# A change to a kernel

A Trainium2 kernel in raw Bass. Each change is traced through the code before it is run; then its result is given, and at the end why.

## The inputs

From the reference program:

~~~python
D_MODEL = 1024
BATCH = 1
SEQ = 128
DEPTH = 2
DEC_BATCH = 1
DEC_SEQ = 256
PAST_LEN = 128
GRID_W = 64
MOD_CHUNKS = 6
EPS = 1e-6
POOL_WIDTH = D_MODEL // 2
POOL_GROUPS = 4
POOL_GROUP_W = POOL_WIDTH // POOL_GROUPS
POOL_WINDOWS = (2, 4, 8, 16)
N_Q_HEADS = 8
N_KV_HEADS = 2
GQA_GROUP = N_Q_HEADS // N_KV_HEADS
HEAD_DIM = 64
ATTN_WIDTH = N_Q_HEADS * HEAD_DIM
KV_WIDTH = N_KV_HEADS * HEAD_DIM
WINDOW = 128
BLOCK = 128
ROPE_BASE = 10000.0
ATTN_SCALE = HEAD_DIM ** -0.5
SSD_HEADS = 16
SSD_HEADDIM = 64
SSD_INNER = SSD_HEADS * SSD_HEADDIM
SSD_GROUPS = 2
HEADS_PER_GROUP = SSD_HEADS // SSD_GROUPS
D_STATE = 128
CONV_W = 5
CHUNK = 128
CONV_CH = SSD_INNER + 2 * SSD_GROUPS * D_STATE
N_BRANCH = 3
D_FF = 4 * D_MODEL
IN_SIZES = (POOL_WIDTH, ATTN_WIDTH, KV_WIDTH, KV_WIDTH, SSD_INNER, CONV_CH, 2 * SSD_HEADS, N_BRANCH * D_MODEL)
IN_COLS = sum(IN_SIZES)
kernel_name = "hybrid_pool_swa_ssd_prefix_dit_step"
~~~

The reference program's inputs, by name, type and shape:

~~~text
x_prompt: float32 [1, 128, 1024]
x_sample: float32 [1, 256, 1024]
cache_k: float32 [1, 2, 128, 2, 64]
cache_v: float32 [1, 2, 128, 2, 64]
state_ssd: float32 [1, 2, 2, 16, 64, 128]
c: float32 [1, 1024]
c_ctx: float32 [1024]
w_mod: float32 [2, 1024, 6144]
b_mod: float32 [2, 6144]
norm1_g: float32 [2, 1024]
norm2_g: float32 [2, 1024]
w_in: float32 [2, 1024, 6944]
pool_w: float32 [2, 4, 128, 128]
pool_scale: float32 [2, 512]
w_pool_o: float32 [2, 512, 1024]
q_norm_g: float32 [2, 64]
k_norm_g: float32 [2, 64]
attn_sink: float32 [2, 8]
w_attn_o: float32 [2, 512, 1024]
conv_w: float32 [2, 5, 1536]
conv_b: float32 [2, 1536]
dt_bias: float32 [2, 2, 16]
a_log: float32 [2, 2, 16]
d_skip: float32 [2, 16]
ssd_norm_g: float32 [2, 1024]
w_ssd_o: float32 [2, 1024, 1024]
w_out: float32 [2, 1024, 1024]
w_mlp1: float32 [2, 1024, 4096]
w_mlp2: float32 [2, 4096, 1024]
~~~

## The kernel

This version passes the check below. Parts that the changes do not touch are left out, as marked.

~~~python
from contextlib import ExitStack
import numpy as np
import concourse.bass as bass
from concourse import mybir
F32 = mybir.dt.float32
F32R = mybir.dt.float32r
ALU = mybir.AluOpType
ACT = mybir.ActivationFunctionType
AX_X = mybir.AxisListType.X
P = 128
D = 1024
KT = D // P
DEPTH = 2
CTX = 128
LAT = 256
T = CTX + LAT
TT = T // P
EPS = 1e-6
HD = 64
NQ, NKV = 8, 2
NQK = NQ + NKV
# ... lines 22 to 27 left out
INNER = 1024
DFF = 4096
C_POOL, C_Q, C_K, C_Z = 0, 512, 1024, 1280
C_XBC = C_Z + INNER
# ... lines 32 to 36 left out
CPW = 2 + CTX + 2 + LAT + 2
CVW = CTX + 2 + LAT
PPW = 8 + CTX + 8 + LAT + 8
SEG = ((0, CTX), (CTX, T))
# ... lines 41 to 49 stand in the diff
    def run(l, name, n, first=0):
        return [(l, name, i) for i in range(first, first + n)]
    out = []
# ... lines 53 to 66 stand in the diff
        for i in range(64):
            out += run(l, "mlp", 1, i) + [mods[n] for n in NEXT_MOD.get(i, ()) if mods]
# ... lines 69 to 83 left out
def tile_banks():
    banks, used = {}, {0: None, 1: None, 2: None, 3: None}
    lru = [0, 1, 2, 3]
    def claim(tile, among=(0, 1, 2, 3)):
        b = next(x for x in lru if x in among)
        lru.remove(b)
        lru.append(b)
        banks[tile] = (b, used[b])
        used[b] = tile
    free = (0, 1, 2, 3)
# ... lines 94 to 100 stand in the diff
                for t in range(TT):
                    claim((l, name, t), free)
        elif name == "z":
# ... lines 104 to 106 left out
        elif name[0:3] == "mod":
            if l == 0 and i == 0:
                claim((l, name, 0), (3,))
        elif name in ("poa", "pob", "aoa", "aob"):
            for m in range(2):
                claim((l, name, 2 * i + m), free)
# ... lines 113 to 121 stand in the diff
GATED = {"poa": 0, "pob": 1, "aoa": 2, "aob": 3, "so": 4}
CONST = {}
# ... lines 124 to 128 left out
CONST_COLS = _c
def constants():
# ... lines 131 to 143 left out
    rope = np.zeros((P, 2, 2, HD), np.float32)
    for t in range(2):
        pos = t * P + r
        for half, at in enumerate((pos // GRID_W, pos % GRID_W)):
# ... lines 148 to 165 left out
def backbone_step(nc, consts, x_prompt, x_sample, cache_k, cache_v, state_ssd, c, c_ctx, w_mod, b_mod, norm1_g,
# ... lines 167 to 171 left out
    w_mod_r, w_in_r, w_po_r, w_ao_r = rows(w_mod), rows(w_in), rows(w_pool_o), rows(w_attn_o)
# ... lines 173 to 189 left out
    with ExitStack() as ctx:
        def sb(name, shape, dt=F32):
            return ctx.enter_context(nc.sbuf_tensor(name, shape, dt))
# ... lines 193 to 195 left out
        def sem(name):
            return ctx.enter_context(nc.semaphore(name))
# ... lines 198 to 204 left out
        (ahi_all, ahi), (alo_all, alo) = rows_of("ahi"), rows_of("alo")
# ... lines 206 to 218 left out
        tb = sb("tb", [P, 4, 392])
# ... lines 220 to 224 left out
        kvc = sb("kvc", [P, 2, P])
# ... lines 226 to 231 left out
        bank = [ctx.enter_context(nc.psum_tensor(f"bank{i}", [P, 512], F32)) for i in range(4)]
        seg_ps = ctx.enter_context(nc.psum_tensor("seg_ps", [P, 2, 512], F32))
        y_ps = ctx.enter_context(nc.psum_tensor("y_ps", [P, 2, 512], F32))
        aux = y_ps[:, 1, :]
        ybank = y_ps[:, 0, :]
# ... lines 237 to 239 left out
        ident, upper, lower, ones = const("ident"), const("upper"), const("lower"), const("ones")
        rope = const("rope").rearrange("p (t s d) -> p t s d", t=2, s=2)
        edge = const("edge").rearrange("p (g e i) -> p g e i", g=4, e=2)
        comb, eps = const("comb"), const("eps")
# ... lines 244 to 250 stand in the diff
        merged = arena_g[:, 4 * T:].rearrange("p (k t) -> p k t", k=KT)
        val = arena_g[:, 0:TT * P].rearrange("p (t n) -> p t n", t=TT)
        qk = arena_g[:, TT * P:TT * P + 1920].rearrange("p (t n) -> p t n", t=TT)
        rtmp = arena_g[:, 2304:4224].rearrange("p (t n) -> p t n", t=TT)
# ... lines 255 to 259 left out
        qT = arena_s[:, 0:1536].rearrange("p (h t) -> p h t", h=4)
        kT = arena_s[:, 1536:2560].rearrange("p (h t) -> p h t", h=2)
        prob = arena_s[:, 2560:3328].rearrange("p (h t) -> p h t", h=2)
        kdup = arena_s[:, 2560:3584].rearrange("p (n c) -> p n c", n=4)
# ... lines 264 to 266 left out
        cpad = arena_s[:, 6544:6544 + 2 * CPW].rearrange("p (j t) -> p j t", j=2)
# ... lines 268 to 282 left out
        dtb, alog, dskip = bcast[:, 136:168], bcast[:, 168:200], bcast[:, 200:216]
        (dtr, dtv, dta, dte, dtw, dtl, dtm, dtd, dtf, adt, acs, eac, etot, wdec) = [dts[:, i] for i in range(14)]
# ... lines 285 to 287 left out
        ssq = small[:, 32:62]
        rsq = small[:, 64:94]
# ... lines 290 to 292 left out
        const_loaded, x_loaded, param_loaded, column_loaded = (sem("const_loaded"), sem("x_loaded"), sem("param_loaded"),
# ... lines 294 to 296 left out
        xtrans, pads_zeroed = sem("xtrans"), sem("pads_zeroed")
        ptrans, pcol_ready = sem("ptrans"), sem("pcol_ready")
        sq_ready, sq_used, sq_summed = sem("sq_ready"), sem("sq_used"), sem("sq_summed")
# ... lines 300 to 307 stand in the diff
        sadd_ready = sem("sadd_ready")
        pT_done, pT_ready, pv_done, attn_hi, attn_ready = (sem("pT_done"), sem("pT_ready"), sem("pv_done"),
                                                           sem("attn_hi"), sem("attn_ready"))
        cpad_ready, conv_ready, silu_ready, xtm_done, xtm_ready = (sem("cpad_ready"), sem("conv_ready"),
                                                   sem("silu_ready"), sem("xtm_done"), sem("xtm_ready"))
# ... lines 313 to 316 left out
        dt_step, dt_act, adt_ready, cum_done, acs_ready, rem_ready, decay_ready, wdec_ready = (
            sem("dt_step"), sem("dt_act"), sem("adt_ready"), sem("cum_done"), sem("acs_ready"), sem("rem_ready"),
# ... lines 319 to 330 left out
        scaled_ready, relu_ready, hid_hi, hid_ready = sem("scaled_ready"), sem("relu_ready"), sem("hid_hi"), sem("hid_ready")
# ... lines 332 to 338 stand in the diff
        def step_end(l, name, i, m=None):
            u = UNIT[l, name, i]
            return STEP_ENDS[u] if m is None else STEP_ENDS[u] - STEPS_OF.get(name, 2) + m + 1
# ... lines 342 to 368 left out
        def tm_cols(i):
            return slice(i * P, (i + 1) * P)
        CV = ((0, P), (CTX + 2, CTX + 2 + P), (CTX + 2 + P, CVW))
        @block.sync
        def _(sp):
# ... lines 374 to 387 left out
            def tall(l, name, i, w, k0, c0):
                issue(l, name, i, w[k0:k0 + 512, c0:c0 + 256], 256)
# ... lines 390 to 419 left out
            for l in range(DEPTH):
                for i in range(32 - MOD_GAP, 32 if l else 0):
                    mod(l, "mod2", i)
                def first_mod2(name, i):
                    for n in FIRST_MOD2.get((name, i), ()) if l == 0 else ():
                        mod(0, "mod2", n)
                for kq in range(4):
                    u = UNIT[l, "kvd", kq]
                    sp.wait_ge(gemm_step, STEP_ENDS[u - RAW])
                    dst = raw[u % RAW].rearrange("p (k n) -> p k n", k=2)
                    src = w_in_r[l * D + kq * 256:l * D + kq * 256 + 256, :].rearrange("(k p) n -> p k n", p=P)
                    sp.dma_start(dst[:, :, 0:256], src[:, :, C_K:C_K + 256]).then_inc(raw_loaded[u % RAW], 16)
# ... lines 432 to 445 stand in the diff
                    w = w_po_r if name[0] == "p" else w_ao_r
                    tall(l, name, i, w, l * 512, (512 if name[2] == "b" else 0) + i * 256)
# ... lines 448 to 452 left out
                def store_states(g):
                    for e in range(2):
                        sp.wait_ge(state_staged, (l * 2 + g) * 2 + e + 1)
                        a = (l * 2 + e) * 1024 + g * 512
# ... lines 457 to 475 stand in the diff
                        sp.wait_ge(state_out, (l * 2 + 1) * 32)
# ... lines 477 to 494 left out
                for j in range(64):
                    q, b, kh = j // 16, (j % 8) // 2, j % 2
# ... lines 497 to 509 left out
        def _(pe):
# ... lines 511 to 523 left out
            for l in range(DEPTH):
                def claim(tile):
                    b, before = BANKS[tile]
                    if before is not None:
                        signal, value = freed(before)
                        pe.wait_ge(signal, value)
                    return bank[b]
# ... lines 531 to 533 left out
                def gemm_cm(name, i, hi, lo, k0, first, last, cols=T):
                    uh, ul = (w.rearrange("p (k n) -> p k n", k=4) for w in halves(UNIT[l, name, i]))
                    for m in range(2):
                        tile = (l, name, 2 * i + m if first and last else i - i % 2 + m)
                        dst = (claim(tile) if first else bank[BANKS[tile][0]])[:, 0:cols]
                        for k in range(4):
                            nc.tensor.matmul(dst, uh[:, k, tm_cols(m)], hi[k0 + k], start=first and k == 0, stop=False)
                            nc.tensor.matmul(dst, uh[:, k, tm_cols(m)], lo[k0 + k], start=False, stop=False)
                            ins = nc.tensor.matmul(dst, ul[:, k, tm_cols(m)], hi[k0 + k], start=False, stop=last and k == 3)
                        ins.then_inc(gemm_step, 1)
# ... lines 544 to 570 left out
                def mod_columns(of, part):
                    n, at = ((4, 384), (8, 416))[part]
                    pe.wait_ge(modrow_ready, of * 2 + part + 1)
                    for j in range(4):
                        ins = nc.tensor.matmul(aux[:, at + 2 * n * j:at + 2 * n * (j + 1)], modrow[:, tm_cols(j)],
                                               comb[:, 0:2 * n], start=True, stop=True, skip_group_check=True)
                    ins.then_inc(modcol_done, 1)
# ... lines 578 to 603 left out
                def first_mod2(name, i):
                    for n in FIRST_MOD2.get((name, i), ()) if l == 0 else ():
                        gemm_mod(0, "mod2", n)
# ... lines 607 to 613 left out
                def x_transposes(j):
                    pe.wait_ge(silu_ready, l * 12 + j + 1)
                    if j >= 2:
                        pe.wait_ge(xtm_ready, l * 10 + j - 1)
                    src = tb[:, 2 + j % 2, 0:CVW] if j < 8 else bc_cm[:, j - 8, :]
# ... lines 619 to 649 stand in the diff
                    a, b = (384, 512) if t == 0 else (0, 384)
# ... lines 651 to 662 left out
                def prob_transposes(i):
                    t, hp = pairs[i]
# ... lines 665 to 671 left out
                def pv(i):
                    t, hp = pairs[i]
# ... lines 674 to 681 left out
                def pool_mix(g):
                    pe.wait_ge(pooled_ready, l * 4 + g + 1)
                    dst = claim((l, "pmix", g))
                    nc.tensor.matmul(dst[:, 0:CTX], pw[:, g, :], pu[:, g, 8:8 + CTX], start=True, stop=True,
                                     skip_group_check=True)
                    nc.tensor.matmul(dst[:, CTX:T], pw[:, g, :], pu[:, g, 16 + CTX:16 + T], start=True,
                                     stop=True, skip_group_check=True).then_inc(pmix_done, 1)
                fillers = [(name, i) for name, n in POOL_FILL + SSD_FILL for i in range(n)]
                filled = [0]
                def fill(n=1):
                    for _ in range(n):
                        name, i = fillers[filled[0]]
                        filled[0] += 1
                        if name in GATES:
                            gemm_cm(name, i, ahi, alo, 4 * (i % 2), i % 2 == 0, i % 2 == 1)
                            continue
                        if name == "poa" and i == 0:
                            pe.wait_ge(pmix_ready, l * 4 + 4)
                        if name == "aoa" and i == 0:
# ... lines 701 to 706 stand in the diff
                    prob_transposes(i)
# ... lines 708 to 718 stand in the diff
                for i in range(6):
                    ins = nc.tensor.matmul(seg_ps[:, i // 4, tm_cols(i % 4)], adt_slots[:, tm_cols(i)], tri[i % 2], start=True, stop=True,
# ... lines 721 to 877 left out
        def _(act):
# ... lines 879 to 900 left out
            for l in range(DEPTH):
                convw, convb, n1col, n2col, pscol, ssdcol, bmcol = columns(l)
                def ahead(name, i):
                    weights_to(split_end(l, name, i))
# ... lines 905 to 916 left out
                def h_rows(k_range):
                    for k in k_range:
                        act.wait_ge(t_ready, l * KT + k + 1)
                        for v, (a, b) in enumerate(SEG):
                            ins = nc.scalar.activation(ahi[k][:, a:b], tb[:, 2 + k % 2, a:b], ACT.Identity,
                                                       bias=modcs[:, l, k, v:v + 1], scale=coefs[:, l, 0, k, v:v + 1])
# ... lines 923 to 927 left out
                def mod_rows(of, part):
                    name = ("mod1", "mod2")[part]
                    done(name, (15, 31)[part], of=of)
                    if of == 0 and part == 1:
                        act.wait_ge(pooled_ready, 4)
                    if of * 2 + part:
                        act.wait_ge(modcol_done, of * 2 + part)
                    src = seg_ps[:, part, :] if of else bank[BANKS[of, name, 0][0]][:]
                    nc.scalar.copy(modrow, src).then_inc(modrow_ready, 1)
# ... lines 937 to 955 left out
                for t in range(TT):
                    done("kvd", 3, t)
                    src = bank[BANKS[l, "kvd", t][0]]
# ... lines 959 to 969 stand in the diff
                    for m in range(2):
                        j = 2 * b + m
                        done("xbc", 2 * b + 1, m)
                        if j >= 2:
                            act.wait_ge(conv_ready, l * 12 + j - 1)
# ... lines 975 to 980 stand in the diff
                        dst = tb[:, 2 + j % 2, 0:CVW] if j < 8 else bc_cm[:, j - 8, :]
                        nc.scalar.activation(dst, tb[:, 2 + j % 2, 0:CVW], ACT.Silu).then_inc(silu_ready, 1)
                def x_copies(b):
                    for j in (2 * b, 2 * b + 1):
                        act.wait_ge(xtm_done, l * 10 + j + 1)
# ... lines 986 to 1001 stand in the diff
                        g = 2 * b + m
# ... lines 1003 to 1025 stand in the diff
                    act.wait_ge(nbias_ready, l * 12 + i + 1)
                    if i:
# ... lines 1028 to 1032 left out
                    nc.scalar.activation(sexp, sadd, ACT.Exp).then_inc(sexp_ready, 1)
                def attn_round(i):
                    t, hp = i // 4, i % 4
                    act.wait_ge(pv_done, l * 12 + i + 1)
                    nc.scalar.copy(bhi[4 + hp][:, tm_cols(t)], ybank[:, 384:512]).then_inc(attn_hi, 1)
                def pool_round(g):
                    act.wait_ge(pmix_done, l * 4 + g + 1)
                    src = bank[BANKS[l, "pmix", g][0]]
                    nc.scalar.activation(bhi[g][:, :], src[:, 0:T], ACT.Copy, scale=pscol[:, g:g + 1]).then_inc(pmix_hi, 1)
# ... lines 1042 to 1061 left out
                def fill(n=1):
                    for _ in range(n):
                        name, i = filler[filled[0]]
                        filled[0] += 1
# ... lines 1066 to 1071 stand in the diff
                    fill()
                    act.wait_ge(pT_done, l * 12 + i + 1)
# ... lines 1074 to 1084 stand in the diff
                nc.scalar.copy(acs_hi, acsT).then_inc(acsT_ready, 1)
                nc.scalar.activation(acs_part, acsT, ACT.Copy, scale=full_part).then_inc(acsT_ready, 1)
                act.wait_ge(cum_done, l + 1)
                nc.scalar.copy(acs, aux[:, 0:96]).then_inc(acs_ready, 1)
                nc.scalar.activation(eac, aux[:, 0:96], ACT.Exp).then_inc(acs_ready, 1)
                nc.scalar.activation(etot, aux[:, 96:192], ACT.Exp).then_inc(acs_ready, 1)
                act.wait_ge(rem_ready, l + 1)
                nc.scalar.activation(wdec, dtm, ACT.Exp).then_inc(decay_ready, 1)
                def seg_exp(g, i):
# ... lines 1094 to 1098 left out
                    nc.scalar.activation(rows, seg_ps[:].rearrange("p b n -> p (b n)"), ACT.Relu, scale=-1.0).then_inc(seg_taken, 1)
# ... lines 1100 to 1201 left out
        def _(dve):
# ... lines 1203 to 1207 left out
            def link(ins):
                linked[0] += 1
                ins.then_inc(dve_link, 1)
                dve.wait_ge(dve_link, linked[0])
# ... lines 1212 to 1221 left out
            for l in range(DEPTH):
                convw, convb, n1col, n2col, pscol, ssdcol, bmcol = columns(l)
                modc, coef = modcs[:, l], coefs[:, l]
                def ahead(name, i):
                    weights_to(split_end(l, name, i))
                def done(name, i, m=None):
                    dve.wait_ge(gemm_step, step_end(l, name, i, m))
                def norm_rows():
# ... lines 1230 to 1236 left out
                    for k in range(KT):
                        dve.wait_ge(h_hi, l * 2 * KT + k + 1)
                        row = tb[:, 2 + k % 2, :]
# ... lines 1240 to 1256 left out
                def modulation(of, part):
# ... lines 1258 to 1263 left out
                    nc.vector.tensor_tensor(modcs[:, of, a:b, :].rearrange("p (n j) v -> p n j v", j=4),
# ... lines 1265 to 1267 left out
                        .then_inc(modc_ready, 1)
                    dve.wait_ge(modc_ready, of * 2 + part + 1)
# ... lines 1270 to 1279 left out
                for a, b in ((0, 2), (2 + CTX, 4 + CTX), (4 + T, 6 + T)):
                    nc.vector.memset(cpad[:, :, a:b], 0.0).then_inc(pads_zeroed, 1)
                for a, b in ((0, 8), (8 + CTX, 16 + CTX), (16 + T, 24 + T)):
                    nc.vector.memset(pu[:, :, a:b], 0.0).then_inc(pads_zeroed, 1)
# ... lines 1284 to 1311 stand in the diff
                    for t in range(TT):
                        link(nc.vector.tensor_tensor(qkh[:, t], qkh[:, t], rsq[:, 10 * t:10 * t + 10].unsqueeze(2)
                                                     .to_broadcast([P, NQK, HD]), ALU.mult))
# ... lines 1315 to 1318 left out
                    ins.then_inc(qkn_ready, 1)
                    dve.wait_ge(qkn_ready, l + 1)
                def qk_rope():
# ... lines 1322 to 1334 stand in the diff
                    dve.wait_ge(dt_step, l * 3 + 1)
                    nc.vector.scalar_tensor_tensor(dta, dtv, -1.0, dtv, ALU.mult, ALU.max).then_inc(dt_step, 1)
                    dve.wait_ge(dt_act, l * 3 + 1)
                    nc.vector.tensor_scalar(dtw, dte, 1.0, None, ALU.add).then_inc(dt_step, 1)
                    dve.wait_ge(dt_step, l * 3 + 3)
# ... lines 1340 to 1342 left out
                    dve.wait_ge(dt_act, l * 3 + 3)
                    link(nc.vector.tensor_tensor(dtl, dtl, dtd, ALU.mult))
                    link(nc.vector.tensor_tensor(dtl, dtl, dtm, ALU.add))
# ... lines 1346 to 1362 stand in the diff
                    dve.wait_ge(scores_ready, l * 12 + i + 1)
                    link(nc.vector.tensor_reduce(nmax, seg_ps[:, :, 0:n], AX_X, ALU.max, negate=True))
                    nc.vector.scalar_tensor_tensor(nbias, nmax, SCALE, nsink[:, 2 * hp:2 * hp + 2], ALU.mult, ALU.min)\
                        .then_inc(nbias_ready, 1)
                    dve.wait_ge(nbias_ready, l * 12 + i + 1)
                    nc.vector.tensor_tensor(sadd, nbias, sink[:, 2 * hp:2 * hp + 2], ALU.add).then_inc(sadd_ready, 1)
# ... lines 1369 to 1376 left out
                def attn_rest(i):
                    t, hp = i // 4, i % 4
# ... lines 1379 to 1381 left out
                def pooled(g):
                    dve.wait_ge(pwin_ready, l * 4 + g + 1)
                    a, b = 8, 16 + T
                    nc.vector.scalar_tensor_tensor(pu[:, g, a:b], pwin[:, g % 2, a:b], 1.0 / WINDOWS[g], pu[:, g, a:b],
                                                   ALU.mult, ALU.subtract).then_inc(pooled_ready, 1)
                def pool_rest(g):
                    dve.wait_ge(pmix_hi, l * 4 + g + 1)
                    nc.vector.scalar_tensor_tensor(blo[g][:, :], bank[BANKS[l, "pmix", g][0]][:, 0:T], pscol[:, g:g + 1],
                                                   bhi[g][:, :].bitcast(F32), ALU.mult, ALU.subtract).then_inc(pmix_ready, 1)
# ... lines 1391 to 1396 left out
                def fill(n=1):
                    for _ in range(n):
# ... lines 1399 to 1403 left out
                        half, attn = name[2] == "b", name[0] == "a"
                        for m in range(2):
# ... lines 1406 to 1408 left out
                            gated(k, at, (l, name, 2 * i + m), mtmp if attn else merged[:, k, :], gate[k % 4] if attn else merged[:, k, :])
# ... lines 1410 to 1431 stand in the diff
                dve.wait_ge(rows_ready, l * 2 + 1)
                nc.vector.tensor_scalar(acs_row, acs_row.bitcast(F32), keep_row, unit_row, ALU.mult, ALU.add).then_inc(rows_ready, 1)
                dve.wait_ge(acs_ready, l * 3 + 3)
                nc.vector.tensor_tensor(dtm, aux[:, 96:192], acs, ALU.subtract).then_inc(rem_ready, 1)
                dve.wait_ge(decay_ready, l + 1)
                nc.vector.tensor_tensor(wdec, wdec, dta, ALU.mult).then_inc(wdec_ready, 1)
# ... lines 1438 to 1552 left out
                for q in range(4):
                    for b in range(4):
# ... lines 1555 to 1563 left out
                        for m in range(2):
                            k = 2 * b + m
                            row = tb[:, 2 + m, 0:T]
# ... lines 1567 to 1581 left out
        def _(pool):
            pool_links = [0]
            def link(ins):
                pool_links[0] += 1
                ins.then_inc(pool_link, 1)
                pool.wait_ge(pool_link, pool_links[0])
            def square_sum(of, norm):
                for n in range(1, SUMMED):
                    pool.wait_ge(sq_ready, (of * 2 + norm) * KT + n + 1)
                    if n > 1:
                        pool.wait_ge(sq_summed, (of * 2 + norm - 1) * (SUMMED - 1) + n - 1)
# ... lines 1593 to 1610 stand in the diff
                        pool.wait_ge(pooled_ready, l * 4 + g)
                    u = pu[:, g, :]
                    link(nc.gpsimd.tensor_tensor(pwin[:, 0, 1:PPW], u[:, 0:PPW - 1], u[:, 1:PPW], ALU.add))
# ... lines 1614 to 1623 left out
                    ins.then_inc(pwin_ready, 1)
# ... lines 1625 to 1678 left out
def kernel(**inputs):
# ... lines 1680 to 1683 left out
    args.append(nc.dram_tensor("consts_dram", (P, CONST_COLS), F32, kind="ExternalInput").ap())
    for name in _INS:
        a = np.ascontiguousarray(inputs[name])
        arrays[f"in_{name}_dram"] = a
        args.append(nc.dram_tensor(f"in_{name}_dram", a.shape, mybir.dt.from_np(a.dtype), kind="ExternalInput").ap())
    for i, shape in enumerate(_OUTS):
        args.append(nc.dram_tensor(f"out_{i}_dram", shape, F32, kind="ExternalOutput").ap())
# ... lines 1691 to 1693 left out
~~~

## The check

Each version is built for the chip and then run in the instruction-level simulator with its race detector on. The run must end, and the outputs must be finite and agree with the reference within bounds. A version can fail by a data race, a semaphore race, a deadlock, NaN or inf, wrong values, a read of memory that it has not written, or a refusal by the build. The simulator fills memory that was never written with NaN and refuses most reads of bytes that still belong to an earlier tile.

## Change 1, to the kernel above

~~~diff
--- before.py
+++ after.py
@@ -41,9 +41,12 @@
 STEPS_OF = {"mod1": 1, "mod2": 1, "kvd": 3, "q": 3, "z": 3}
 POOL_FILL = (("gpa", 4), ("gpb", 4), ("poa", 2), ("pob", 2))
 SSD_FILL = (("gaa", 4), ("aoa", 2), ("gab", 4), ("aob", 2), ("gsa", 4))
-SSD_SLOTS = ((2, 1, 1, 0, 1, 0, 1, 0, 0, 1, 0, 1, 0), (1, 1, 1, 1, 1, 0, 1, 0, 0, 1, 0, 1, 0))
+SSD_SLOTS = ((1, 1, 1, 0, 1, 0, 1, 0, 0, 1, 0, 1, 0), (1, 1, 1, 1, 1, 0, 1, 0, 0, 1, 0, 1, 0))
 MOD_GAP = 4
-FIRST_MOD2 = {("xbc", 3): range(0, 4), ("xbc", 7): range(4, 8), ("xbc", 11): range(8, 12), ("pool", 3): range(12, 16),
+IN_ORDER = [("xbc", 0), ("xbc", 1), ("pool", 0), ("pool", 1), ("xbc", 2), ("xbc", 3), ("pool", 2), ("pool", 3)]
+IN_ORDER += [("xbc", i) for i in range(4, 12)]
+MIX_ROUND = 2
+FIRST_MOD2 = {("pool", 1): range(0, 4), ("pool", 3): range(4, 8), ("xbc", 7): range(8, 12), ("xbc", 11): range(12, 16),
               **{("round", i): range(16 + 2 * i, 18 + 2 * i) for i in range(8)}}
 NEXT_MOD = {6 * n + 5: range(MOD_GAP + 4 * n, MOD_GAP + 4 * n + 4) for n in range(10)}
 def unit_order():
@@ -53,14 +56,14 @@
     for l in range(DEPTH):
         out += run(0, "mod1", 16) if l == 0 else run(l, "mod2", MOD_GAP, 32 - MOD_GAP)
         out += run(l, "kvd", 4) + run(l, "q", 4)
-        for u in run(l, "xbc", 12) + run(l, "pool", 4):
-            out += [u] + [(0, "mod2", n) for n in FIRST_MOD2.get(u[1:], ()) if l == 0]
-        fill = [u for name, n in POOL_FILL for u in run(l, name, n)]
+        for name, i in IN_ORDER:
+            out += [(l, name, i)] + [(0, "mod2", n) for n in FIRST_MOD2.get((name, i), ()) if l == 0]
+        fill = [u for name, n in POOL_FILL + SSD_FILL for u in run(l, name, n)]
+        out.append(fill[0])
         for i in range(12):
-            out.append(fill[i])
+            out.append(fill[i + 1])
             out += [(0, "mod2", n) for n in FIRST_MOD2.get(("round", i), ()) if l == 0]
-        for name, n in SSD_FILL:
-            out += run(l, name, n)
+        out += fill[13:]
         out += run(l, "z", 8) + run(l, "gsb", 4) + run(l, "so", 8) + run(l, "wo", 8)
         mods = run(l + 1, "mod1", 16) + run(l + 1, "mod2", 32 - MOD_GAP) if l + 1 < DEPTH else []
         out += mods[0:MOD_GAP]
@@ -94,7 +97,7 @@
     for l, name, i in ORDER:
         if (l, name, i) == (0, "xbc", 0):
             free = (0, 1, 2)
-        if (l, name, i) == (0, "gaa", 0):
+        if (l, name, i) == (0, "poa", 1):
             free = (0, 1, 2, 3)
         if name in ("kvd", "q"):
             if i == 0:
@@ -113,9 +116,9 @@
         elif i % 2 == 0:
             for m in range(2):
                 claim((l, name, i + m), free)
-        if name == "gpa" or name == "gpb":
-            if name == "gpb" and i in (0, 1, 2, 3):
-                claim((l, "pmix", i), free)
+        fill = [(name, i) for name, n in POOL_FILL for i in range(n)]
+        if (name, i) in fill and 0 <= fill.index((name, i)) - MIX_ROUND - 1 < 4:
+            claim((l, "pmix", fill.index((name, i)) - MIX_ROUND - 1), free)
     return banks
 BANKS = tile_banks()
 GATES = {"gpa": 0, "gpb": 1, "gaa": 2, "gab": 3, "gsa": 4, "gsb": 5}
@@ -244,7 +247,7 @@
         hi_part, full_part, keep_row, unit_row, keep_col, unit_col = (const("slot")[:, i:i + 1] for i in range(6))
         own_head = const("slot")[:, 6:10]
         tri = (upper, lower)
-        qkT_at = (seg_ps[:, 0, :], seg_ps[:, 1, :], ybank, aux, seg_ps[:, 0, :])
+        qkT_at = (ybank, aux, ybank, aux, ybank)
         crow = arena_s[0:16, 0:P]
         modrow = arena_s[:, 4096 + 4 * PPW:4096 + 4 * PPW + 512]
         gate = [arena_g[:, k * T:(k + 1) * T] for k in range(4)]
@@ -300,8 +303,8 @@
         modrow_ready, modcol_done, modc_ready = sem("modrow_ready"), sem("modcol_done"), sem("modc_ready")
         t_ready, h_hi, h_ready = sem("t_ready"), sem("h_hi"), sem("h_ready")
         x_wo, x_mlp = sem("x_wo"), sem("x_mlp")
-        qkv_ready, qksq_ready, qkn_ready, qkrot_half, qkrot_ready = (sem("qkv_ready"), sem("qksq_ready"),
-                                                         sem("qkn_ready"), sem("qkrot_half"), sem("qkrot_ready"))
+        qkv_ready, qksq_ready, qkn_ready, qkrot_ready = (sem("qkv_ready"), sem("qksq_ready"), sem("qkn_ready"),
+                                                         sem("qkrot_ready"))
         qkT_done, qkT_ready = sem("qkT_done"), sem("qkT_ready")
         scores_ready, nbias_ready, probs_exp, sexp_ready, probs_ready = (sem("scores_ready"), sem("nbias_ready"),
                                                             sem("probs_exp"), sem("sexp_ready"), sem("probs_ready"))
@@ -332,7 +335,7 @@
         shift_hi = sem("shift_hi")
         root_ready, qkss_ready, qkroot_ready, yroot_ready = (sem("root_ready"), sem("qkss_ready"), sem("qkroot_ready"),
                                                              sem("yroot_ready"))
-        hid_sq, kdup_ready, pwin_ready = sem("hid_sq"), sem("kdup_ready"), sem("pwin_ready")
+        hid_sq, kdup_ready, pwin_ready, tap_ready = sem("hid_sq"), sem("kdup_ready"), sem("pwin_ready"), sem("tap_ready")
         kv_out, out_staged, out_stored, ytm_done = sem("kv_out"), sem("out_staged"), sem("out_stored"), sem("ytm_done")
         dve_link, pool_link, kvd_ready, act_free = sem("dve_link"), sem("pool_link"), sem("kvd_ready"), sem("act_free")
         block = ctx.enter_context(nc.Block())
@@ -432,14 +435,9 @@
                     sp.dma_start(dst[:, :, 256:KVD_COLS], src[:, :, C_DT:C_DT + 32]).then_inc(raw_loaded[u % RAW], 16)
                 for kq in range(4):
                     wide(l, "q", kq, w_in_r, l * D + kq * 256, C_Q)
-                for b in range(6):
-                    for kh in range(2):
-                        tall(l, "xbc", 2 * b + kh, w_in_r, l * D + kh * 512, C_XBC + b * 256)
-                        first_mod2("xbc", 2 * b + kh)
-                for b in range(2):
-                    for kh in range(2):
-                        tall(l, "pool", 2 * b + kh, w_in_r, l * D + kh * 512, C_POOL + b * 256)
-                        first_mod2("pool", 2 * b + kh)
+                for name, i in IN_ORDER:
+                    tall(l, name, i, w_in_r, l * D + (i % 2) * 512, (C_XBC if name == "xbc" else C_POOL) + (i // 2) * 256)
+                    first_mod2(name, i)
                 def gate_unit(name, i):
                     tall(l, name, i, w_in_r, l * D + (i % 2) * 512, C_GATE + GATES[name] * 512 + (i // 2) * 256)
                 def out_unit(name, i):
@@ -457,19 +455,20 @@
                         sp.dma_start(new_state_r[a:a + 512, :].rearrange("(k p) n -> p k n", p=P),
                                      stage[:, 1 + e, :].rearrange("p (k n) -> p k n", k=4)).then_inc(state_out, 16)
                 rounds = [(gate_unit, name, i) for name, n in POOL_FILL[0:2] for i in range(n)]
-                rounds += [(out_unit, name, i) for name, n in POOL_FILL[2:4] for i in range(n)]
+                rounds += [(out_unit, name, i) for name, n in POOL_FILL[2:4] for i in range(n)] + [(gate_unit, "gaa", 0)]
                 for r, (load, name, i) in enumerate(rounds):
                     load(name, i)
-                    first_mod2("round", r)
+                    first_mod2("round", r - 1)
                     if r == 0:
                         sp.wait_ge(qkn_ready, l + 1)
                         sp.dma_start(new_k_r[l * P:l * P + P, :], qk[:, 0, 512:640]).then_inc(kv_out, 16)
                         sp.dma_start(new_v_r[l * P:l * P + P, :], val[:, 0, :]).then_inc(kv_out, 16)
                 for name, n in SSD_FILL:
-                    for i in range(n):
+                    for i in range(name == "gaa", n):
                         (gate_unit if name in GATES else out_unit)(name, i)
                     if name == "gaa":
                         sp.wait_ge(pmix_done, l * 4 + 4)
+                        sp.wait_ge(conv_ready, l * 12 + 12)
                         load_states(0)
                     if name == "aob":
                         store_states(0)
@@ -619,31 +618,28 @@
                     for t, (a, b) in enumerate(CV):
                         ins = nc.tensor.transpose(seg_ps[:, j % 2, tm_cols(t)], src[:, a:b], ident)
                     ins.then_inc(xtm_done, 1)
-                for b in range(6):
-                    for kh in range(2):
-                        gemm_cm("xbc", 2 * b + kh, ahi, alo, 4 * kh, kh == 0, kh == 1)
-                        first_mod2("xbc", 2 * b + kh)
-                    if b >= 1:
-                        x_transposes(2 * b - 2)
-                        x_transposes(2 * b - 1)
-                for b in range(2):
-                    for kh in range(2):
-                        gemm_cm("pool", 2 * b + kh, ahi, alo, 4 * kh, kh == 0, kh == 1)
-                        first_mod2("pool", 2 * b + kh)
-                pe.wait_ge(qkrot_ready, l + 1)
-                pe.wait_ge(xtm_ready, l * 10 + 10)
-                for t in range(TT):
-                    for hp in range(4):
-                        ins = nc.tensor.transpose(qkT_at[t][:, tm_cols(hp)], qk[:, t, tm_cols(hp)], ident)
-                    ins.then_inc(qkT_done, 1)
-                pe.wait_ge(kdup_ready, l * 4 + 4)
-                for kv in range(2):
-                    if kv:
-                        pe.wait_ge(qkT_ready, l * 5 + 1)
-                    for n in range(4):
-                        ins = nc.tensor.transpose(qkT_at[3 + kv][:, tm_cols(n)], kdup[:, n, tm_cols(kv)], ident)
-                    ins.then_inc(qkT_done, 1)
-                pe.wait_ge(qkT_ready, l * 5 + 5)
+                def qk_transposes(tiles):
+                    for n in tiles:
+                        if n == 0:
+                            pe.wait_ge(qkrot_ready, l + 1)
+                            if l:
+                                pe.wait_ge(modc_ready, l * 2 + 2)
+                        if n >= 2:
+                            pe.wait_ge(qkT_ready, l * 5 + n - 1)
+                        if n == 3:
+                            pe.wait_ge(kdup_ready, l * 4 + 4)
+                        for i in range(4):
+                            src = qk[:, n, tm_cols(i)] if n < TT else kdup[:, i, tm_cols(n - TT)]
+                            ins = nc.tensor.transpose(qkT_at[n][:, tm_cols(i)], src, ident)
+                        ins.then_inc(qkT_done, 1)
+                for name, i in IN_ORDER:
+                    gemm_cm(name, i, ahi, alo, 4 * (i % 2), i % 2 == 0, i % 2 == 1)
+                    first_mod2(name, i)
+                    if name == "xbc" and i >= 2 and i % 2:
+                        x_transposes(i - 3)
+                        x_transposes(i - 2)
+                    if name == "xbc":
+                        qk_transposes({7: (0, 1), 9: (2, 3), 10: (4,)}.get(i, ()))
                 pairs = [(t, hp) for t in range(TT) for hp in range(4)]
                 def scores(i):
                     t, hp = pairs[i]
@@ -701,6 +697,9 @@
                             pe.wait_ge(attn_ready, l * 12 + 12)
                         gemm_cm(name, i, bhi, blo, 4 if name[0] == "a" else 0, True, True)
                 pe.wait_ge(param_loaded, (l + 1) * 9 * 16)
+                fill()
+                pe.wait_ge(qkT_ready, l * 5 + 5)
+                pe.wait_ge(xtm_ready, l * 10 + 10)
                 scores(0)
                 for i in range(12):
                     fill()
@@ -708,11 +707,11 @@
                     if i < 11:
                         scores(i + 1)
                     first_mod2("round", i)
-                    if 4 <= i < 8:
-                        pool_mix(i - 4)
+                    if 0 <= i - MIX_ROUND < 4:
+                        pool_mix(i - MIX_ROUND)
                     pv(i)
-                if l == 0:
-                    mod_columns(0, 1)
+                    if l == 0 and i == 9:
+                        mod_columns(0, 1)
                 pe.wait_ge(modc_ready, l * 2 + 2)
                 pe.wait_ge(adt_ready, l + 1)
                 pe.wait_ge(probs_exp, l * 24 + 24)
@@ -959,11 +958,18 @@
                     nc.scalar.copy(qk[:, t, 512:640], src[:, 0:128])
                     nc.scalar.copy(val[:, t, :], src[:, 128:256]).then_inc(qkv_ready, 1)
                     nc.scalar.copy(dtr[:, t * 32:t * 32 + 32], src[:, 256:KVD_COLS]).then_inc(kvd_ready, 1)
+                act.wait_ge(dt_step, l * 3 + 2)
+                nc.scalar.activation(dte, dta, ACT.Exp, scale=-1.0).then_inc(dt_act, 1)
+                nc.scalar.activation(dtf[:, 0:32], alog, ACT.Exp).then_inc(dt_act, 1)
+                act.wait_ge(dt_step, l * 3 + 3)
+                nc.scalar.activation(dtl, dtw, ACT.Ln).then_inc(dt_act, 1)
                 if l:
                     mod_rows(l, 1)
                 ahead("q", 3)
                 for t in range(TT):
                     done("q", 3, t)
+                    nc.scalar.activation(rtmp[:, t, 512:640], qk[:, t, 512:640], ACT.Square).then_inc(qksq_ready, 1)
+                    nc.scalar.activation(rtmp[:, t, 0:512], bank[BANKS[l, "q", t][0]][:], ACT.Square).then_inc(qksq_ready, 1)
                     nc.scalar.copy(qk[:, t, 0:512], bank[BANKS[l, "q", t][0]][:]).then_inc(qkv_ready, 1)
                 def conv_in(b):
                     ahead("xbc", 2 * b + 1)
@@ -975,6 +981,15 @@
                         src = bank[BANKS[l, "xbc", j][0]]
                         nc.scalar.copy(cpad[:, j % 2, 2:2 + CTX], src[:, 0:CTX])
                         nc.scalar.copy(cpad[:, j % 2, 4 + CTX:4 + T], src[:, CTX:T]).then_inc(cpad_ready, 1)
+                def first_tap(b):
+                    for j in (2 * b, 2 * b + 1):
+                        act.wait_ge(cpad_ready, l * 12 + j + 1)
+                        if 2 <= j < 10:
+                            act.wait_ge(xtm_done, l * 10 + j - 1)
+                        elif j >= 10:
+                            act.wait_ge(silu_ready, l * 12 + j - 1)
+                        nc.scalar.activation(tb[:, 2 + j % 2, 0:CVW], cpad[:, j % 2, 0:CVW], ACT.Identity, bias=convb[:, j:j + 1],
+                                             scale=convw[:, 0, j:j + 1]).then_inc(tap_ready, 1)
                 def conv_out(b):
                     for j in (2 * b, 2 * b + 1):
                         act.wait_ge(conv_ready, l * 12 + j + 1)
@@ -986,16 +1001,7 @@
                         src = seg_ps[:, j % 2, 0:T].rearrange("p (t n) -> p t n", t=TT)
                         dst = xbuf[:, :, tm_cols(j)] if j < 8 else b_tm[:, :, tm_cols(j - 8)]
                         nc.scalar.copy(dst, src).then_inc(xtm_ready, 1)
-                act.wait_ge(pads_zeroed, (l + 1) * 6)
-                for b in range(6):
-                    conv_in(b)
-                    if b:
-                        x_copies(b - 1)
-                    conv_out(b)
-                    if b == 0:
-                        act.wait_ge(qkss_ready, l + 1)
-                        nc.scalar.activation(rsq, ssq, ACT.Sqrt, bias=eps, scale=1.0 / HD).then_inc(qkroot_ready, 1)
-                for b in range(2):
+                def pool_in(b):
                     ahead("pool", 2 * b + 1)
                     for m in range(2):
                         done("pool", 2 * b + 1, m)
@@ -1003,23 +1009,40 @@
                         src = bank[BANKS[l, "pool", g][0]]
                         nc.scalar.copy(pu[:, g, 8:8 + CTX], src[:, 0:CTX])
                         nc.scalar.copy(pu[:, g, 16 + CTX:16 + T], src[:, CTX:T]).then_inc(pu_ready, 1)
-                act.wait_ge(dt_step, l * 3 + 2)
-                nc.scalar.activation(dte, dta, ACT.Exp, scale=-1.0).then_inc(dt_act, 1)
-                nc.scalar.activation(dtf[:, 0:32], alog, ACT.Exp).then_inc(dt_act, 1)
-                act.wait_ge(dt_step, l * 3 + 3)
-                nc.scalar.activation(dtl, dtw, ACT.Ln).then_inc(dt_act, 1)
-                act.wait_ge(qkrot_ready, l + 1)
-                act.wait_ge(param_loaded, (l + 1) * 9 * 16)
-                for n, src in enumerate((qk[:, 1, 512:640], qk[:, 2, 512:640], kvc[:, 0, :], qk[:, 0, 512:640])):
-                    nc.scalar.copy(kdup[:, n, :].rearrange("p (h a d) -> p h a d", h=2, a=2),
-                                          src.rearrange("p (h d) -> p h d", h=2).unsqueeze(2).to_broadcast([P, 2, 2, 64]))\
-                        .then_inc(kdup_ready, 1)
-                for t in range(TT):
-                    act.wait_ge(qkT_done, l * 5 + t + 1)
-                    nc.scalar.copy(qT[:, :, tm_cols(t)], qkT_at[t].rearrange("p (h t) -> p h t", h=4)).then_inc(qkT_ready, 1)
-                for kv in range(2):
-                    act.wait_ge(qkT_done, l * 5 + 4 + kv)
-                    nc.scalar.copy(kT[:, kv, :], qkT_at[3 + kv]).then_inc(qkT_ready, 1)
+                def kdup_rows():
+                    act.wait_ge(qkrot_ready, l + 1)
+                    act.wait_ge(param_loaded, (l + 1) * 9 * 16)
+                    for n, src in enumerate((qk[:, 1, 512:640], qk[:, 2, 512:640], kvc[:, 0, :], qk[:, 0, 512:640])):
+                        nc.scalar.copy(kdup[:, n, :].rearrange("p (h a d) -> p h a d", h=2, a=2),
+                                       src.rearrange("p (h d) -> p h d", h=2).unsqueeze(2).to_broadcast([P, 2, 2, 64]))\
+                            .then_inc(kdup_ready, 1)
+                def qk_copies(tiles):
+                    for n in tiles:
+                        act.wait_ge(qkT_done, l * 5 + n + 1)
+                        if n < TT:
+                            dst, src = qT[:, :, tm_cols(n)], qkT_at[n].rearrange("p (h t) -> p h t", h=4)
+                        else:
+                            dst, src = kT[:, n - TT, :], qkT_at[n]
+                        nc.scalar.copy(dst, src).then_inc(qkT_ready, 1)
+                act.wait_ge(pads_zeroed, (l + 1) * 6)
+                ahead("xbc", 0)
+                act.wait_ge(qkss_ready, l + 1)
+                nc.scalar.activation(rsq, ssq, ACT.Sqrt, bias=eps, scale=1.0 / HD).then_inc(qkroot_ready, 1)
+                for b in range(6):
+                    conv_in(b)
+                    if b:
+                        x_copies(b - 1)
+                    first_tap(b)
+                    if b == 4:
+                        qk_copies((0, 1))
+                    if b == 5:
+                        qk_copies((2, 3, 4))
+                    if b < 2:
+                        pool_in(b)
+                    if b < 5:
+                        conv_out(b)
+                    if b == 2:
+                        kdup_rows()
                 def prob_exp(i):
                     t = i // 4
                     n = P if t == 0 else 3 * P
@@ -1066,6 +1089,7 @@
                         ahead(name, i)
                         if name in GATES and i % 2 == 1:
                             gate_rows(name, i)
+                fill()
                 prob_exp(0)
                 for i in range(12):
                     n = 1 if i < 4 else 3
@@ -1074,11 +1098,13 @@
                     nc.scalar.copy(probT[:, :, 0:n * P], y_ps[:, :, 0:n * P]).then_inc(pT_ready, 1)
                     if i < 11:
                         prob_exp(i + 1)
-                    if 4 <= i < 8:
-                        pool_round(i - 4)
+                    if 0 <= i - MIX_ROUND < 4:
+                        pool_round(i - MIX_ROUND)
                     attn_round(i)
-                if l == 0:
-                    mod_rows(0, 1)
+                    if i == 1:
+                        conv_out(5)
+                    if l == 0 and i == 7:
+                        mod_rows(0, 1)
                 act.wait_ge(acsT_done, l + 1)
                 done("pob", 1)
                 acsT = seg_ps[:].rearrange("p b n -> p (b n)")[:, 0:6 * P]
@@ -1284,28 +1310,20 @@
                 dve.wait_ge(param_loaded, (l + 1) * 9 * 16)
                 link(nc.vector.tensor_scalar(nsink, sink, -1.0, None, ALU.mult))
                 ahead("kvd", 3)
-                ahead("q", 3)
-                if l:
-                    modulation(l, 1)
-                def conv(b):
-                    ahead("xbc", 2 * b + 1)
-                    for j in (2 * b, 2 * b + 1):
-                        dve.wait_ge(cpad_ready, l * 12 + j + 1)
-                        if 2 <= j < 10:
-                            dve.wait_ge(xtm_done, l * 10 + j - 1)
-                        elif j >= 10:
-                            dve.wait_ge(silu_ready, l * 12 + j - 1)
+                def conv(channels):
+                    for j in channels:
+                        dve.wait_ge(tap_ready, l * 12 + j + 1)
                         row, src = tb[:, 2 + j % 2, 0:CVW], cpad[:, j % 2, :]
-                        link(nc.vector.tensor_scalar(row, src[:, 0:CVW], convw[:, 0, j:j + 1], convb[:, j:j + 1], ALU.mult, ALU.add))
                         for w in range(1, CONV_W):
                             ins = nc.vector.scalar_tensor_tensor(row, src[:, w:w + CVW], convw[:, w, j:j + 1], row, ALU.mult, ALU.add)
                             if w < CONV_W - 1:
                                 link(ins)
                         ins.then_inc(conv_ready, 1)
                 def qk_norm():
-                    dve.wait_ge(qksq_ready, l + 1)
+                    dve.wait_ge(qksq_ready, (l + 1) * 6)
                     heads = [P, TT, NQK, HD]
                     nc.vector.tensor_reduce(ssq, rtmp.rearrange("p t (h d) -> p t h d", d=HD), AX_X, ALU.add).then_inc(qkss_ready, 1)
+                    ahead("xbc", 1)
                     dve.wait_ge(qkroot_ready, l + 1)
                     link(nc.vector.reciprocal(rsq, rsq))
                     qkh = qk.rearrange("p t (h d) -> p t h d", d=HD)
@@ -1322,13 +1340,21 @@
                     qkh = qk.rearrange("p t (h d) -> p t h d", d=HD)
                     rt = rtmp.rearrange("p t (h d) -> p t h d", d=HD)
                     for t in (1, 2):
-                        link(nc.vector.tensor_tensor(rt[:, 0], qkh[:, t], rope[:, t - 1, 0:1, :].to_broadcast([P, NQK, HD]), ALU.mult))
-                        dve.wait_ge(qkrot_half, l * 4 + 2 * t)
+                        x = qk[:, t, :].rearrange("p (a j i) -> p a j i", j=2, i=16)
+                        turned = rtmp[:, t, :].rearrange("p (a j i) -> p a j i", j=2, i=16)
+                        s = rope[:, t - 1, 1, :].rearrange("p (a j i) -> p a j i", a=2, j=2)
+                        nc.vector.tensor_tensor(rt[:, 0], qkh[:, t], rope[:, t - 1, 0:1, :].to_broadcast([P, NQK, HD]), ALU.mult)
+                        for j in range(2):
+                            half = s[:, :, j, :].unsqueeze(1).to_broadcast([P, NQK, 2, 16])
+                            ins = nc.vector.tensor_tensor(turned[:, :, j, :].rearrange("p (h a) i -> p h a i", a=2),
+                                                          x[:, :, 1 - j, :].rearrange("p (h a) i -> p h a i", a=2), half, ALU.mult)
+                        link(ins)
                         ins = nc.vector.tensor_tensor(qkh[:, t], rt[:, 0], rt[:, t], ALU.add)
                         if t == 1:
                             link(ins)
                     ins.then_inc(qkrot_ready, 1)
                 def softplus():
+                    dve.wait_ge(kvd_ready, (l + 1) * TT)
                     by_t = lambda v: v.rearrange("p (t h) -> p t h", t=TT)
                     wide = lambda v: v.unsqueeze(1).to_broadcast([P, TT, 2 * SH])
                     nc.vector.tensor_tensor(by_t(dtv), by_t(dtr), wide(dtb), ALU.add).then_inc(dt_step, 1)
@@ -1346,17 +1372,23 @@
                     link(nc.vector.tensor_tensor(dtl, dtl, dte, ALU.mult))
                     link(nc.vector.scalar_tensor_tensor(dta, dtv, 0.0, dtl, ALU.max, ALU.add))
                     link(nc.vector.scalar_tensor_tensor(by_t(adt), by_t(dta), -1.0, wide(dtf[:, 0:32]), ALU.mult, ALU.mult))
+                def slot_columns():
                     nc.vector.tensor_copy(adt_slots.rearrange("p (i s h) -> p i s h", s=8, h=4), adt.rearrange("p (i h) -> p i h", h=4)
                                           .unsqueeze(2).to_broadcast([P, 24, 8, 4])).then_inc(adt_ready, 1)
-                conv(0)
+                softplus()
+                ahead("q", 3)
+                ahead("xbc", 0)
                 qk_norm()
-                conv(1)
+                ahead("pool", 0)
+                conv((0, 1))
+                ahead("pool", 1)
                 qk_rope()
-                for b in range(2, 6):
-                    conv(b)
-                for b in range(2):
-                    ahead("pool", 2 * b + 1)
-                softplus()
+                ahead("xbc", 2)
+                ahead("xbc", 3)
+                conv((2, 3))
+                if l:
+                    modulation(l, 1)
+                ahead("pool", 3)
                 def head_max(i):
                     t, hp = i // 4, i % 4
                     n = P if t == 0 else 3 * P
@@ -1410,22 +1442,32 @@
                             if attn:
                                 dve.wait_ge(gated_ready, l * 24 + at + 1)
                                 link(nc.vector.tensor_tensor(merged[:, k, :], merged[:, k, :], mtmp, ALU.add))
-                for g in range(4):
-                    pooled(g)
+                for b in (2, 3, 4):
+                    ahead("xbc", 2 * b + 1)
+                    conv((2 * b, 2 * b + 1))
+                    pooled(b - 2)
+                ahead("xbc", 11)
+                conv((10,))
+                fill()
                 head_max(0)
                 for i in range(12):
                     head_norm(i)
-                    if i < 8:
+                    if i < 7:
                         fill()
                     if i < 11:
                         head_max(i + 1)
-                    if 4 <= i < 8:
-                        pool_rest(i - 4)
+                    if 0 <= i - MIX_ROUND < 4:
+                        pool_rest(i - MIX_ROUND)
                     attn_rest(i)
-                    if i >= 8:
+                    if i == 0:
+                        conv((11,))
+                        pooled(3)
+                    if i >= 7:
                         fill()
-                if l == 0:
-                    modulation(0, 1)
+                    if l == 0 and i == 10:
+                        modulation(0, 1)
+                    if i == 10:
+                        slot_columns()
                 dve.wait_ge(acsT_ready, l * 2 + 2)
                 link(nc.vector.scalar_tensor_tensor(acs_row, acs_hi.bitcast(F32), hi_part, acs_part, ALU.mult, ALU.add))
                 nc.vector.tensor_scalar(acs_hi, acs_row.bitcast(F32), keep_col, unit_col, ALU.mult, ALU.add).then_inc(rows_ready, 1)
@@ -1593,18 +1635,6 @@
                     nc.gpsimd.tensor_tensor(sq_sum, tb[:, 0, 0:T] if n == 1 else sq_sum, tb[:, n % 2, 0:T], ALU.add)\
                         .then_inc(sq_summed, 1)
             for l in range(DEPTH):
-                pool.wait_ge(qkv_ready, (l + 1) * 6)
-                nc.gpsimd.tensor_tensor(rtmp, qk, qk, ALU.mult).then_inc(qksq_ready, 1)
-                pool.wait_ge(qkn_ready, l + 1)
-                for t in (1, 2):
-                    x = qk[:, t, :].rearrange("p (a j i) -> p a j i", j=2, i=16)
-                    dst = rtmp[:, t, :].rearrange("p (a j i) -> p a j i", j=2, i=16)
-                    s = rope[:, t - 1, 1, :].rearrange("p (a j i) -> p a j i", a=2, j=2)
-                    for j in range(2):
-                        half = s[:, :, j, :].unsqueeze(1).to_broadcast([P, NQK, 2, 16])
-                        nc.gpsimd.tensor_tensor(dst[:, :, j, :].rearrange("p (h a) i -> p h a i", a=2),
-                                                x[:, :, 1 - j, :].rearrange("p (h a) i -> p h a i", a=2), half, ALU.mult)\
-                            .then_inc(qkrot_half, 1)
                 for g in range(4):
                     pool.wait_ge(pu_ready, l * 4 + g + 1)
                     if g:
~~~

### Trace

1. Hunks, in order.
 - SSD_SLOTS loses one fill; new IN_ORDER and MIX_ROUND; FIRST_MOD2 is re-keyed.
 - `unit_order` interleaves xbc and pool, puts one fill unit before the rounds, and moves gaa 0 into round 11.
 - `tile_banks`: bank 3 is released at poa 1; pmix claims follow fill positions 3 to 6.
 - `qkT_at` leaves seg_ps and alternates ybank and aux.
 - Semaphore qkrot_half is removed and tap_ready added.
 - Sync: loads follow IN_ORDER; 13 round loads; one more wait on conv_ready.
 - PE: `qk_transposes` run inside the xbc loop; one fill and two waits before `scores(0)`; pool mix and mod columns move earlier.
 - ACT: softplus activations come first; squares into rtmp; `first_tap`, `pool_in`, `kdup_rows` and `qk_copies` are interleaved; `conv_out(5)` is deferred to round 1.
 - DVE: conv starts at tap 1; rope halves move here; softplus comes first; `pooled` is interleaved; `slot_columns` comes late.
 - GpSimd: the square and the rope halves are removed.

2. Order constants. POOL_FILL has 4+4+2+2 = 12 units and SSD_FILL 4+2+4+2+4 = 16. `fill[0]`, then `fill[1]`..`fill[12]`, gives 13 units, the last being gaa 0, and `fill[13:]` holds 15. Sync's `rounds` has 12 units plus gaa 0, and `range(name == "gaa", n)` starts gaa at 1. The old SSD_SLOTS[0] sums to 8, as does SSD_SLOTS[1], 16 together; the new total of 15 matches the 15 units left. `first_mod2("round", r - 1)` on Sync puts the mod units after `fill[r]`, as `unit_order` does. The counts agree.

3. pmix claims. Position minus 3 in 0..3 means gpa 3 and gpb 0, 1, 2. PE issues `fill[i+1]` in round i, then `pool_mix(i - 2)`: round 2 issues fill 3 and mixes g = 0. The static claim order matches the issue order.

4. Squares on ACT. Does `nc.scalar.activation(rtmp[:, t, 512:640], qk[:, t, 512:640], ACT.Square)` read qk before ACT's own copy landed? Between them stands `act.wait_ge(dt_step, l * 3 + 2)`. DVE raises that only after `dve.wait_ge(kvd_ready, (l + 1) * TT)`, and kvd_ready is raised by a later copy on the ACT queue, which the Trainium skill gives as strict FIFO. The read is ordered. Two increments per t over three tiles give 6, which is DVE's `(l + 1) * 6`.

5. Softplus moved forward. DVE waits for kvd_ready before reading dtr; ACT then waits for dt_step and answers with dt_act; only afterwards do both engines run `ahead("q", 3)`. DVE has already run `ahead("kvd", 3)`, so this exchange waits on nothing behind it.

6. Rope on DVE. For t = 1 the three products write rtmp tile 0 and the two halves of tile 1, and `link(ins)` on the last waits before the ADD. The ADD for t = 1 is linked before the t = 2 products overwrite `rt[:, 0]`. The operands are SBUF slices in the forms that GpSimd used. No GpSimd line raises qkrot_half any more, and the only DVE wait on it is gone too.

7. First tap. ACT waits for cpad_ready j+1 before reading cpad. For j = 2 it waits for xtm_done 1, so the transpose of tb slot 2 is over; for j = 10 it waits for silu_ready 9. DVE waits for tap_ready j+1 before using `row`, and ACT's next `conv_in` for that cpad slot waits for conv_ready j+1. The two engines alternate with a semaphore each way.

8. PE against ACT, first trips at l = 0. PE issues xbc 0, 1, pool 0, 1, xbc 2, 3, then `x_transposes(0)`, which needs silu_ready 1. ACT gets there by `conv_in(0)`, `first_tap(0)`, `pool_in(0)` (pool 1 is already issued), `conv_out(0)`. DVE provides conv 0 and 1 after `qk_norm`, whose root ACT has issued before the loop. At b = 1, `x_copies(0)` needs xtm_done 2, which PE gives before pool 2. These trips proceed.

9. Middle trips. After xbc 7 PE runs `x_transposes(4)`, `(5)`, then qk tiles 0 and 1, which wait only for qkrot_ready, raised by DVE after conv 0 and 1. At l = 1 it also waits for modc_ready 4, which DVE raises after conv 2 and 3. After xbc 9 come `x_transposes(6)`, `(7)` and tiles 2 and 3. Tile 2 waits for qkT_ready 1 and tile 3 for qkT_ready 2 and kdup_ready 4. ACT supplies kdup at the end of b = 2. At b = 4 it passes `conv_in(4)` (xbc 9, already issued), `x_copies(3)`, `first_tap(4)`, and then `qk_copies((0, 1))` raises qkT_ready to 2. Tiles 2 and 3 pass.

10. Last trip: can tile 4 start? The table is `{7: (0, 1), 9: (2, 3), 10: (4,)}`. After the gemm of xbc 10 and before that of xbc 11, PE meets `pe.wait_ge(qkT_ready, l * 5 + n - 1)` with n = 4, so at l = 0 it waits for qkT_ready 3. The third increment is the copy of tile 2, and the only call that makes it is `if b == 5: qk_copies((2, 3, 4))`. In iteration b = 5 ACT first runs `conv_in(5)`, which for m = 0 executes `done("xbc", 2 * b + 1, m)`, that is `done("xbc", 11, 0)`.

11. Could that `done` be met earlier? `step_end` gives STEP_ENDS minus 2 plus 1, the first of unit xbc 11's two steps. gemm_cm raises gemm_step once per m, and every unit placed before xbc 11 in IN_ORDER leaves the count one short of it. No mod2 unit lies between xbc 10 and 11, since FIRST_MOD2 hangs units after pool 1, pool 3, xbc 7 and xbc 11. So gemm_step needs a matmul of xbc 11, which PE's own stream holds behind qkT_ready 3.

12. The cycle: PE waits for qkT_ready 3 before xbc 11; ACT waits for xbc 11 before the copy that makes qkT_ready 3. qkT_ready is raised in `qk_copies` alone among the printed lines, at 2 by then. DVE cannot break the cycle: its remaining conv trips wait on tap_ready from ACT. The wait itself guards real reuse, because `qkT_at[2]` and `qkT_at[4]` are both ybank.

13. Remaining places, briefly. `conv_out(5)` at round 1, `conv((11,))` at DVE round 0, and the poa 1 claim of bank 3 in round 8 all lie after this point. How `freed` treats a mod2 tile is left out. No earlier unordered access was found in steps 4 to 9, and the new tap operands are ordinary ACT scale and bias columns.

14. Weighing. Steps 10 to 12 give a circular wait, met in layer 0 on every schedule, before attention starts. Nothing found earlier competes with it. The forecast is that the run stops with PE held before xbc 11 and ACT held in `conv_in(5)`: a deadlock.

Verdict before the run: it deadlocks (chance of passing: 3 in 100).

### Result

The version deadlocked.

~~~text
DeadlockException: Deadlock detected!
simulate(): machine quiescent with 64 timeline(s) still parked — deadlock:
  core 0 I-10158: parked on SemWait { wait: SyncWait { sync_type: semaphore, id: 110, ant_name: Some("gemm_step"), wait_mode: sem_ge_imm, wait_value: Some(83), wait_reg: None }, receive_overhead_ns: 4 }
  core 0 I-12700: parked on SemWait { wait: SyncWait { sync_type: semaphore, id: 215, ant_name: Some("tap_ready"), wait_mode: sem_ge_imm, wait_value: Some(11), wait_reg: None }, receive_overhead_ns: 7 }
  core 0 I-15356: parked on SemWait { wait: SyncWait { sync_type: semaphore, id: 163, ant_name: Some("rows_ready"), wait_mode: sem_ge_imm, wait_value: Some(2), wait_reg: None }, receive_overhead_ns: 35 }
[cut]
~~~

## Trying a fix

Steps 10 to 12 found this. gemm_step 83 is ACT's `done("xbc", 11, 0)` in layer 0; tap_ready 11 is DVE's `conv((10,))`. PE's own line, on qkT_ready 3, is not among those shown before the cut. This repair lets xbc 11 issue before tile 4 waits.

~~~diff
--- before.py
+++ after.py
@@ -640,5 +640,5 @@
                         x_transposes(i - 2)
                     if name == "xbc":
-                        qk_transposes({7: (0, 1), 9: (2, 3), 10: (4,)}.get(i, ()))
+                        qk_transposes({7: (0, 1), 9: (2, 3), 11: (4,)}.get(i, ()))
                 pairs = [(t, hp) for t in range(TT) for hp in range(4)]
                 def scores(i):
~~~

PE issues xbc 11 and `x_transposes(8)` and `(9)` before tile 4 waits for qkT_ready 3. ACT therefore passes `conv_in(5)` and `x_copies(4)`, copies tile 2, and releases ybank. The transpose order and the five counts stay unchanged. No new buffer is used. The remaining risk is a hidden fault in the rounds, where pool mix, mod columns and `conv_out(5)` moved and several lines are left out. Chance of passing: 84 in 100.

The patched version passed the check.

The run confirms that the circular wait is gone and that no second fault hid behind it in the simulator; the patched version was not run on a chip. The patch cures the fault. It gives up only tile 4's place between xbc 10 and 11. "The transpose order" stays "unchanged" only among the five tiles: `x_transposes(8)` and `(9)` now precede tile 4. Copying tile 2 at b = 4 would likewise break the cycle.

## Why change 1 failed

The deciding rule is in the code: a wait whose only remaining increment lies behind that wait never ends. Before the change, PE transposed the five tiles after all xbc and pool units, and ACT copied them after its conv and pool loops, so no matmul unit stood between a reuse wait and the copy that met it. A chip would hang too: the Trainium skill's page on debugging hangs lists unsatisfiable semaphore waits as a cause (not run).

The trace in hindsight. The forecast was right, by the real cause. Steps 10 to 12 decided it. Step 11's "leave the count one short of it" recounts in layer 0 to 16 (mod1) + 12 (kvd) + 12 (q) + 22 (xbc 0 to 10) + 8 (pool) + 12 (mod2) = 82, one below the count that ACT waits for. Step 9's trips hold. Step 13 left `freed` open because its lines are left out; the patched version's pass raised no objection there. The trace named no second fault, and the run showed none.

To carry over. When transposes sharing a bank are moved between the matmul units of a loop, check for each reuse wait that the copy raising it does not sit behind anything that PE issues only after that wait, whether the copy's engine waits for it directly or through another engine.
